# Transformer block with stick-breaking and chunked attention, gated feed-forward and embedding gate

A Trainium2 kernel in Tile, and a series of changes to it. Each change is traced through the code, then its result is given.

The kernel keeps the 256 tokens resident in SBUF and streams every weight matrix in pieces: `load` brings a piece into a `raw` slot through `nc.sync`, `split` cuts it into an F32R high part `hi` and remainder `lo`, and `products` accumulates three products per tile in PSUM. `flush` walks the list `pieces`, calls `prefetch` for loads and splits ahead of the current piece, runs a group's `post` after its last piece, and takes tasks from the deque `tasks` in between. The tasks carry the input transposes, the norms, the attention steps and the residual transposes, and a piece whose `needs` are not in `done` runs tasks until they are. Norm statistics go to `rstd` per token on partitions and to `rbc` per token on columns, and posts multiply by them after the matmul. Tile derives waits from the order in which reads and writes are traced and from the slots of each tag.

## The reference

~~~python
import jax, jax.numpy as jnp
from jax import lax
import numpy as np
D_MODEL = 2048
BATCH = 1
SEQ = 256
DEPTH = 1
CHUNK = 64
HEAD_DIM = 128
N_HEADS_SB = 8
N_HEADS_CA = 8
W_SB = N_HEADS_SB * HEAD_DIM
W_CA = N_HEADS_CA * HEAD_DIM
LEFT_CHUNKS = 8
BAND = (LEFT_CHUNKS + 1) * CHUNK
REL_CLIP = 128
N_REL = REL_CLIP + CHUNK
Q_BLOCK = 128
D_FF = -(-8 * D_MODEL // (3 * 256)) * 256
D_PLE = 256
EPS = 1e-6
NEG = -1e30
IN_COLS = 3 * W_SB + 3 * W_CA + 2 * D_MODEL
kernel_name = "hybrid_stickbreak_chunkrel_block"
def rmsnorm(x, g):
    xf = x.astype(jnp.float32)
    y = xf * lax.rsqrt(jnp.mean(xf * xf, axis=-1, keepdims=True) + EPS)
    return (y * g.astype(jnp.float32)).astype(x.dtype)
def stick_breaking_attention(q, k, v):
    B, S, H, Dh = q.shape
    scale = Dh ** -0.5
    outs = []
    for qb in range(S // Q_BLOCK):
        t0 = qb * Q_BLOCK
        t1 = t0 + Q_BLOCK
        kb = k[:, :t1]
        vb = v[:, :t1]
        z = jnp.einsum('bqhd,bkhd->bhqk', q[:, t0:t1], kb).astype(jnp.float32) * scale
        past = jnp.arange(t1)[None, :] < jnp.arange(t0, t1)[:, None]
        log_keep = jnp.where(past, jax.nn.log_sigmoid(-z), 0.0)
        between = lax.cumsum(log_keep, axis=3, reverse=True) - log_keep
        a = jnp.where(past, jnp.exp(jax.nn.log_sigmoid(z) + between), 0.0)
        outs.append(jnp.einsum('bhqk,bkhd->bqhd', a.astype(v.dtype), vb))
    return jnp.concatenate(outs, axis=1)
def chunked_relpos_attention(q, k, v, rel_bias):
    B, S, H, Dh = q.shape
    nc = S // CHUNK
    pad = LEFT_CHUNKS * CHUNK
    scale = Dh ** -0.5
    kp = jnp.pad(k, ((0, 0), (pad, 0), (0, 0), (0, 0)))
    vp = jnp.pad(v, ((0, 0), (pad, 0), (0, 0), (0, 0)))
    qc = jnp.moveaxis(q.reshape(B, nc, CHUNK, H, Dh), 1, 0)
    s_loc = jnp.arange(BAND)[None, :]
    rel = s_loc - (jnp.arange(CHUNK)[:, None] + pad)
    rel_idx = jnp.clip(rel, -REL_CLIP, CHUNK - 1) + REL_CLIP
    bias = rel_bias.astype(jnp.float32)[:, rel_idx]
    def one_chunk(args):
        c, qblk = args
        start = c * CHUNK
        kb = lax.dynamic_slice_in_dim(kp, start, BAND, axis=1)
        vb = lax.dynamic_slice_in_dim(vp, start, BAND, axis=1)
        valid = (start + s_loc) >= pad
        z = jnp.einsum('bqhd,bkhd->bhqk', qblk, kb).astype(jnp.float32) * scale + bias
        w = jax.nn.softmax(jnp.where(valid, z, NEG), axis=-1)
        return jnp.einsum('bhqk,bkhd->bqhd', w.astype(v.dtype), vb)
    out = lax.map(one_chunk, (jnp.arange(nc), qc))
    return jnp.moveaxis(out, 0, 1).reshape(B, S, H, Dh)
def setup_inputs(seed: int = 0) -> dict:
    key = jax.random.key(seed)
    ks = jax.random.split(key, 16)
    f32 = jnp.float32
    def w(k, shape, fan_in):
        return jax.random.normal(k, shape, f32) * fan_in ** -0.5
    def gain(k, shape):
        return 1.0 + 0.05 * jax.random.normal(k, shape, f32)
    return {
        "x": jax.random.normal(ks[0], (BATCH, SEQ, D_MODEL), f32),
        "p": jax.random.normal(ks[1], (DEPTH, BATCH, SEQ, D_PLE), f32),
        "w_in": w(ks[2], (DEPTH, D_MODEL, IN_COLS), D_MODEL),
        "w_sb_out": w(ks[3], (DEPTH, W_SB, D_MODEL), W_SB),
        "w_ca_out": w(ks[4], (DEPTH, W_CA, D_MODEL), W_CA),
        "w_mix_out": w(ks[5], (DEPTH, D_MODEL, D_MODEL), D_MODEL),
        "rel_bias": 0.3 * jax.random.normal(ks[6], (DEPTH, N_HEADS_CA, N_REL), f32),
        "g_mix": gain(ks[7], (DEPTH, D_MODEL)),
        "g_ffn": gain(ks[8], (DEPTH, D_MODEL)),
        "g_ple": gain(ks[9], (DEPTH, D_MODEL)),
        "g_final": gain(ks[10], (D_MODEL,)),
        "w_ffn_in": w(ks[11], (DEPTH, D_MODEL, 2 * D_FF), D_MODEL),
        "w_ffn_out": w(ks[12], (DEPTH, D_FF, D_MODEL), D_FF),
        "w_ple_in": w(ks[13], (DEPTH, D_PLE, D_MODEL), D_PLE),
        "w_ple_gate": w(ks[14], (DEPTH, D_MODEL, D_MODEL), D_MODEL),
    }
def reference(x, p, w_in, w_sb_out, w_ca_out, w_mix_out, rel_bias, g_mix, g_ffn, g_ple, g_final,
              w_ffn_in, w_ffn_out, w_ple_in, w_ple_gate):
    B, S, _ = x.shape
    splits = [W_SB, 2 * W_SB, 3 * W_SB, 3 * W_SB + W_CA, 3 * W_SB + 2 * W_CA, 3 * W_SB + 3 * W_CA,
              3 * W_SB + 3 * W_CA + D_MODEL]
    for i in range(DEPTH):
        h = rmsnorm(x, g_mix[i])
        proj = h @ w_in[i]
        q_sb, k_sb, v_sb, q_ca, k_ca, v_ca, gate_sb, gate_ca = jnp.split(proj, splits, axis=-1)
        y_sb = stick_breaking_attention(q_sb.reshape(B, S, N_HEADS_SB, HEAD_DIM),
                                        k_sb.reshape(B, S, N_HEADS_SB, HEAD_DIM),
                                        v_sb.reshape(B, S, N_HEADS_SB, HEAD_DIM)).reshape(B, S, W_SB)
        y_ca = chunked_relpos_attention(q_ca.reshape(B, S, N_HEADS_CA, HEAD_DIM),
                                        k_ca.reshape(B, S, N_HEADS_CA, HEAD_DIM),
                                        v_ca.reshape(B, S, N_HEADS_CA, HEAD_DIM),
                                        rel_bias[i]).reshape(B, S, W_CA)
        merged = (jax.nn.sigmoid(gate_sb) * (y_sb @ w_sb_out[i])
                  + jax.nn.sigmoid(gate_ca) * (y_ca @ w_ca_out[i]))
        x = x + merged @ w_mix_out[i]
        h = rmsnorm(x, g_ffn[i])
        g_ff, u_ff = jnp.split(h @ w_ffn_in[i], 2, axis=-1)
        x = x + (jax.nn.silu(g_ff) * u_ff) @ w_ffn_out[i]
        h = rmsnorm(x, g_ple[i])
        x = x + jax.nn.sigmoid(h @ w_ple_gate[i]) * (p[i] @ w_ple_in[i])
    return rmsnorm(x, g_final)
_drawn_inputs = setup_inputs
def setup_inputs(seed=0):
    import zlib
    import numpy as np
    out = dict(_drawn_inputs(seed))
    spreads = {}
    factors = {'g_ple': 7.021}
    for name, (base, spread) in spreads.items():
        noise = np.random.default_rng([zlib.crc32(name.encode()), seed]).standard_normal(out[name].shape)
        drawn = base * np.exp(spread * noise) if base else spread * noise
        out[name] = __import__('jax').numpy.asarray(drawn.astype(out[name].dtype))
    for name, factor in factors.items():
        out[name] = (out[name] * factor).astype(out[name].dtype)
    return out
~~~

## The kernel

This version passes the check below.

~~~python
from collections import deque
from contextlib import ExitStack
import concourse.bass as bass
import concourse.tile as tile
from concourse import mybir
from concourse.masks import make_identity
from concourse._compat import with_exitstack
F32 = mybir.dt.float32
F32R = mybir.dt.float32r
AF = mybir.ActivationFunctionType
ALU = mybir.AluOpType
AX = mybir.AxisListType
PSUM = bass.MemoryType.PSUM
P = 128
S = 256
NT = 2
D = 2048
KD = D // P
HEADS = 8
W = HEADS * P
D_FF = 5632
D_PLE = 256
CHUNK = 64
REL_CLIP = 128
N_REL = REL_CLIP + CHUNK
EPS = 1e-6
NEG = -1e30
SCALE = P**-0.5
NB = 512
FB = 256
FF_BLOCKS = [16, 16, 12]
LOAD_AHEAD = 5
SPLIT_AHEAD = 2
@with_exitstack
def block_kernel(ctx: ExitStack, tc: tile.TileContext, x, p, w_in, w_sb_out, w_ca_out, w_mix_out,
                 rel_bias, g_mix, g_ffn, g_ple, g_final, w_ffn_in, w_ffn_out, w_ple_in, w_ple_gate,
                 out):
    nc = tc.nc
    dma_w = nc.sync
    dma_x = nc.gpsimd
    xr = x[0].rearrange("(t p) d -> p t d", p=P)
    outr = out[0].rearrange("(t p) d -> p t d", p=P)
    cp = ctx.enter_context(tc.tile_pool(name="const", bufs=1))
    wp = ctx.enter_context(tc.tile_pool(name="wts", bufs=1))
    dp = ctx.enter_context(tc.tile_pool(name="dram", bufs=1, space=bass.MemoryType.DRAM))
    ps_mm = ctx.enter_context(tc.tile_pool(name="ps_mm", bufs=4, space=PSUM))
    ps_ax = []
    def aux(name):
        return ps_ax[-1][0].tile([P, ps_ax[-1][1]], F32, tag="ax", name=name)
    nc.scalar.preload_act_table_set("natural_log_exp_and_others")
    def const(name, shape, dt=F32):
        return cp.tile(shape, dt, tag=name, name=name)
    T1 = const("T1", [P, KD, 2, S], F32R)
    T2 = const("T2", [P, KD, 2, S], F32R)
    xT = const("xT", [P, KD, S])
    ident = const("ident", [P, P])
    make_identity(nc, ident)
    ones = const("ones", [P, P])
    nc.gpsimd.memset(ones, 1.0)
    mhalf = const("mhalf", [P, NT])
    nc.gpsimd.memset(mhalf, -0.5)
    pin_d = dp.tile([P, NT, D], F32, tag="pin_d", name="pin_d")
    ext_d = dp.tile([HEADS, P, 384], F32, tag="ext_d", name="ext_d")
    gT = const("gT", [P, 48])
    rbc = const("rbc", [P, S])
    rstd = {n: const(f"rstd_{n}", [P, NT]) for n in ("mix", "ple")}
    sqs = const("sqs", [P, 2, S])
    def square_sum(kt, sq):
        if kt == 0:
            nc.gpsimd.tensor_copy(sqs, sq)
        else:
            nc.gpsimd.tensor_tensor(sqs, sqs, sq, ALU.add)
    def rsqrt(dst, sums, pool, n):
        ms = pool.tile([P, n], F32, tag=f"ms{n}", name="ms")
        nc.vector.tensor_scalar(ms, sums, 1.0 / D, EPS, ALU.mult, ALU.add)
        return nc.gpsimd.tensor_tensor(dst, ms, mhalf[:, 0:1].to_broadcast((P, n)), ALU.pow)
    def norm(n, pool):
        both = sqs[:, 0, :]
        nc.gpsimd.tensor_tensor(both, both, sqs[:, 1, :], ALU.add)
        last = None
        if n in rstd:
            ps = aux("nps")
            for t in range(NT):
                nc.tensor.matmul(ps[:, t : t + 1], both[:, t * P : (t + 1) * P], ones[:, 0:1], start=True, stop=True)
            last = rsqrt(rstd[n], ps[:, :NT], pool, NT)
        if n != "ple":
            ps = aux("rps")
            nc.tensor.matmul(ps[:, :S], ones, both, start=True, stop=True)
            last = rsqrt(rbc, ps[:, :S], pool, S)
        return last
    pieces = []
    tasks = deque()
    done = set()
    def run_task():
        name, fn = tasks.popleft()
        fn()
        if name is not None:
            done.add(name)
    def group(kind, wsrc, n0, kts, lhs, post, needs=lambda kt: None, row0=0, keep=None):
        ncol, nk = (NB, 2) if kind == "row" else (FB, 4)
        g = dict(kind=kind, post=post, lhs=lhs, ps=None, keep=keep)
        kts = list(kts)
        for j in range(0, len(kts), nk):
            part = kts[j : j + nk]
            r = (row0 + j) * P
            pieces.append(dict(
                g=g, kts=part, ncol=ncol, first=j == 0, last=j + nk >= len(kts),
                src=wsrc[r : r + len(part) * P, n0 : n0 + ncol].rearrange("(k p) n -> p k n", p=P),
                needs=[k for k in (needs(kt) for kt in part) if k is not None],
            ))
    def load_x(kt, n):
        cs = slice(kt * P, (kt + n) * P)
        dma_w.dma_start(xt[:, :, cs], xr[:, :, cs])
    def load(pc):
        raw = wp.tile([P, 1024], F32, tag="raw", name="raw", bufs=5)
        pc["raw"] = raw
        n = len(pc["kts"]) * pc["ncol"]
        dst = raw[:, :n].rearrange("p (k n) -> p k n", n=pc["ncol"])
        at = state["loaded"]
        if at == 0:
            for k in range(2):
                if k:
                    load_x(k, 1)
                dma_w.dma_start(dst[:, k, :], pc["src"][:, k, :])
            return
        if at < KD // 2:
            load_x(2 * at, 2)
        dma_w.dma_start(dst, pc["src"])
    def split(pc):
        for k in pc["needs"]:
            while k not in done:
                run_task()
        n = len(pc["kts"]) * pc["ncol"]
        raw = pc.pop("raw")[:, :n]
        if pc["g"]["keep"] is None:
            hi = wp.tile([P, 1024], F32R, tag="hi", name="hi", bufs=3)[:, :n]
            lo = wp.tile([P, 1024], F32R, tag="lo", name="lo", bufs=3)[:, :n]
        else:
            hi, lo = (t[:, pc["kts"][0] * pc["ncol"] :][:, :n] for t in pc["g"]["keep"])
        m = n // 2 if pc is pieces[0] else n
        for c in range(0, n, m):
            nc.scalar.copy(hi[:, c : c + m], raw[:, c : c + m])
            nc.vector.tensor_tensor(lo[:, c : c + m], raw[:, c : c + m], hi.bitcast(F32)[:, c : c + m], ALU.subtract)
        pc["hi"] = hi.rearrange("p (k n) -> p k n", n=pc["ncol"])
        pc["lo"] = lo.rearrange("p (k n) -> p k n", n=pc["ncol"])
    def row_products(ps, lhs, kt, t, hi, lo, a, z):
        xh = lhs[:, kt, 0, t * P : (t + 1) * P]
        xl = lhs[:, kt, 1, t * P : (t + 1) * P]
        nc.tensor.matmul(ps, xh, hi, start=a, stop=False)
        nc.tensor.matmul(ps, xh, lo, start=False, stop=False)
        nc.tensor.matmul(ps, xl, hi, start=False, stop=z)
    def products(pc):
        g = pc["g"]
        if pc["first"]:
            g["ps"] = [ps_mm.tile([P, 512], F32, tag="mm", name=f"mm{t}") for t in range(2)]
        hi, lo, lhs = pc["hi"], pc["lo"], g["lhs"]
        for i, kt in enumerate(pc["kts"]):
            a, z = pc["first"] and i == 0, pc["last"] and i == len(pc["kts"]) - 1
            for t in range(1 if g["keep"] is not None else 2):
                ps = g["ps"][t]
                if g["kind"] == "row":
                    row_products(ps, lhs, kt, t, hi[:, i, :], lo[:, i, :], a, z)
                else:
                    f = slice(t * P, (t + 1) * P)
                    nc.tensor.matmul(ps, hi[:, i, f], lhs[:, kt, :, :].rearrange("p c s -> p (c s)"),
                                     start=a, stop=False)
                    nc.tensor.matmul(ps[:, :S], lo[:, i, f], lhs[:, kt, 0, :], start=False, stop=z)
        del pc["hi"], pc["lo"]
        if pc["last"]:
            g["post"](g["ps"])
            g["ps"] = None
    state = dict(loaded=0, split=0, at=0)
    def prefetch():
        while state["loaded"] < min(len(pieces), state["at"] + LOAD_AHEAD + 1):
            load(pieces[state["loaded"]])
            state["loaded"] += 1
        ahead = 1 if state["at"] < KD // 2 else SPLIT_AHEAD
        while state["split"] < min(len(pieces), state["at"] + ahead + 1):
            split(pieces[state["split"]])
            state["split"] += 1
    def flush(every=1):
        while state["at"] < len(pieces):
            pc = pieces[state["at"]]
            prefetch()
            products(pc)
            state["at"] += 1
            if tasks and state["at"] % every == 0:
                run_task()
    def halves(ps, pool):
        tm = pool.tile([P, S], F32, tag="tm", name="tm", bufs=2)
        nc.scalar.copy(tm, ps[:, S:])
        sm = pool.tile([P, S], F32, tag="sm", name="sm", bufs=2)
        nc.vector.tensor_tensor(sm, ps[:, :S], tm, ALU.add)
        return sm
    def put_split(dst, kt, src):
        nc.scalar.copy(dst[:, kt, 0, :], src)
        nc.vector.tensor_tensor(dst[:, kt, 1, :], src, dst.bitcast(F32)[:, kt, 0, :], ALU.subtract)
    def put_split_gain(dst, kt, src, gain):
        g = gT[:, gain + kt : gain + kt + 1]
        nc.scalar.activation(dst[:, kt, 0, :], src, AF.Identity, scale=g)
        nc.vector.scalar_tensor_tensor(dst[:, kt, 1, :], src, g, dst.bitcast(F32)[:, kt, 0, :],
                                       ALU.mult, ALU.subtract)
    mid_stack = ExitStack()
    mp = mid_stack.enter_context(tc.tile_pool(name="mid", bufs=2))
    start = ExitStack()
    ps_ax.append((start.enter_context(tc.tile_pool(name="ps_st", bufs=4, space=PSUM)), 512))
    sp = start.enter_context(tc.tile_pool(name="start", bufs=1))
    gm = sp.tile([KD, P], F32, tag="gm", name="gm")
    xt = sp.tile([P, NT, D], F32, tag="xt", name="xt")
    pt = sp.tile([P, NT, D_PLE], F32, tag="pt", name="pt")
    dma_x.dma_start(pt, p[0, 0].rearrange("(t p) d -> p t d", p=P))
    gr = sp.tile([2 * KD, P], F32, tag="gr", name="gr")
    for j, gv in enumerate((g_ffn, g_ple)):
        dma_x.dma_start(gr[KD * j : KD * j + KD, :], gv[0].rearrange("(k p) -> k p", p=P))
    pT = sp.tile([P, 2, 2, S], F32R, tag="pT", name="pT")
    def gains(src, c0, n):
        ps = aux("gps")
        nc.tensor.transpose(ps[:, :n], src, ident[:n, :n])
        nc.vector.tensor_copy(gT[:, c0 : c0 + n], ps[:, :n])
    def x_tiles(kt, ps):
        n = ps.shape[1]
        for k in range(n):
            for t in range(NT):
                nc.tensor.transpose(ps[:, k, t * P : (t + 1) * P], xt[:, t, (kt + k) * P : (kt + k + 1) * P], ident)
        for k in range(n):
            g = gT[:, kt + k : kt + k + 1]
            hi = T1[:, kt + k, 0, :]
            if k == 0:
                nc.scalar.activation(hi, ps[:, k, :], AF.Identity, scale=g)
            else:
                nc.vector.tensor_scalar(hi, ps[:, k, :], g, None, ALU.mult)
            nc.vector.scalar_tensor_tensor(T1[:, kt + k, 1, :], ps[:, k, :], g, hi.bitcast(F32),
                                           ALU.mult, ALU.subtract)
            done.add(("hmix", kt + k))
        nc.scalar.copy(xT[:, kt : kt + n, :], ps)
    def x_pair(kt):
        if kt == 0:
            for k in range(2):
                x_tiles(k, ps_mm.tile([P, 512], F32, tag="mm", name="xps")[:, :S].unsqueeze(1))
        else:
            x_tiles(kt, aux("xps").rearrange("p (k n) -> p k n", k=2))
        xk = xT[:, kt : kt + 2, :]
        sq = sp.tile([P, 2, S], F32, tag="sq", name="sq", bufs=2)
        nc.gpsimd.tensor_tensor(sq, xk, xk, ALU.mult)
        square_sum(kt, sq)
    def p_transposes():
        ps = aux("pps")[:, :512].rearrange("p (k s) -> p k s", k=2)
        for k in range(2):
            for t in range(NT):
                nc.tensor.transpose(ps[:, k, t * P : (t + 1) * P], pt[:, t, k * P : (k + 1) * P], ident)
        nc.scalar.copy(pT[:, :, 0, :], ps)
        nc.vector.tensor_tensor(pT[:, :, 1, :], ps, pT.bitcast(F32)[:, :, 0, :], ALU.subtract)
    started = {}
    def mix_norm():
        started["norm"] = norm("mix", sp)
    load_x(0, 1)
    dma_w.dma_start(gm, g_mix[0].rearrange("(k p) -> k p", p=P))
    gains(gm, 0, KD)
    for kt in range(0, KD, 2):
        tasks.append((None, lambda kt=kt: x_pair(kt)))
    tasks.append(("p", p_transposes))
    tasks.append((None, lambda: None))
    tasks.append((None, mix_norm))
    w2 = w_in[0]
    hneed = lambda kt: ("hmix", kt)
    def v_tile():
        return mp.tile([P, NT, NB], F32, tag="v", name="v")
    def scale_v(v, ps):
        for t in range(NT):
            nc.scalar.activation(v[:, t, :], ps[t], AF.Identity, scale=rstd["mix"][:, t : t + 1])
    def pin_post(c):
        def post(ps):
            if c == 0:
                while "v" not in done:
                    run_task()
            st = sp.tile([P, NT, NB], F32, tag="pst", name="pst", bufs=2)
            for t in range(NT):
                nc.scalar.copy(st[:, t, :], ps[t])
            dma_x.dma_start(pin_d[:, :, c * NB : (c + 1) * NB], st)
        return post
    v0 = v_tile()
    group("row", w2, 2 * W, range(KD), T1, lambda ps: tasks.append(("v", lambda: scale_v(v0, ps))), needs=hneed)
    for c in range(4):
        group("row", w_ple_in[0], c * NB, range(2), pT, pin_post(c), needs=lambda kt: "p")
    flush()
    gains(gr, KD, 2 * KD)
    while tasks:
        run_task()
    start.close()
    ps_ax.append((ctx.enter_context(tc.tile_pool(name="ps_ax", bufs=2, space=PSUM)), 1024))
    att = ExitStack()
    ap = att.enter_context(tc.tile_pool(name="att", bufs=2))
    onesr = ap.tile([P, P], F32R, tag="onesr", name="onesr", bufs=1)
    nc.gpsimd.tensor_copy(onesr, ones)
    below = ap.tile([P, P], F32R, tag="below", name="below", bufs=1)
    tri = ap.tile([P, P], F32, tag="e", name="tri", bufs=1)
    nc.gpsimd.affine_select(out=tri, in_=ones, compare_op=ALU.is_gt, fill=0.0, base=0,
                            pattern=[[-1, P]], channel_multiplier=1)
    nc.gpsimd.tensor_copy(below, tri)
    past = ap.tile([P, P], F32, tag="past", name="past", bufs=1)
    nc.gpsimd.affine_select(out=past, in_=ones, compare_op=ALU.is_gt, fill=0.0, base=0,
                            pattern=[[1, P]], channel_multiplier=-1)
    def strictly_past(a):
        for v in (a[:, :512].rearrange("p (b t s) -> p b t s", b=2, t=2)[:, :, 0, :],
                  a[:, 512:].rearrange("p (b s) -> p b s", b=2)):
            nc.vector.tensor_tensor(v, v, past.unsqueeze(1).to_broadcast((P, 2, P)), ALU.mult)
    ext = ap.tile([HEADS, 384], F32, tag="ls", name="ext", bufs=1)
    rb = ap.tile([HEADS, N_REL], F32, tag="rb", name="rb", bufs=1)
    with tc.issue_after(started["norm"].ins):
        dma_x.dma_start(rb, rel_bias[0])
        nc.gpsimd.memset(ext, 0.0)
        nc.gpsimd.tensor_copy(ext[:, 127 : 127 + N_REL], rb)
        nc.gpsimd.tensor_scalar(ext[:, 0:127], ext[:, 0:127], rb[:, 0:1], None, ALU.add)
        nc.gpsimd.tensor_scalar(ext[:, 127 + N_REL :], ext[:, 127 + N_REL :], rb[:, N_REL - 1 :], None, ALU.add)
        dma_x.dma_start(ext_d, ext.unsqueeze(1).to_broadcast((HEADS, P, 384)))
    gates = ap.tile([P, 2, KD, S], F32, tag="gates", name="gates", bufs=1)
    def feat_post(dst, h0, sc, then):
        def post(ps):
            for f in range(2):
                sm = halves(ps[f], mp)
                if sc is None:
                    nc.vector.tensor_tensor(dst[:, h0 + f, :], sm, rbc, ALU.mult)
                else:
                    nc.vector.scalar_tensor_tensor(dst[:, h0 + f, :], sm, sc, rbc, ALU.mult, ALU.mult)
            if then is not None:
                then()
        return post
    def split_y(ps, kt):
        src = ps[:, :512].rearrange("p (k s) -> p k s", k=2)
        nc.scalar.copy(T2[:, kt : kt + 2, 0, :], src)
        nc.vector.tensor_tensor(T2[:, kt : kt + 2, 1, :], src, T2.bitcast(F32)[:, kt : kt + 2, 0, :], ALU.subtract)
        done.add(("y", kt))
        done.add(("y", kt + 1))
    def split_of(*srcs):
        sh = ap.tile([P, 6 * P], F32R, tag="sh", name="sh", bufs=1)
        sl = ap.tile([P, 6 * P], F32R, tag="sl", name="sl", bufs=1)
        c = 0
        for src in srcs:
            shape = list(src.shape[1:])
            n = shape[0] * shape[1] if len(shape) == 2 else shape[0]
            hi, lo = (t[:, c : c + n] for t in (sh, sl))
            hf = hi.bitcast(F32)
            if len(shape) == 2:
                hi, lo, hf = (t.rearrange("p (a b) -> p a b", a=shape[0]) for t in (hi, lo, hf))
            nc.scalar.copy(hi, src)
            nc.vector.tensor_tensor(lo, src, hf, ALU.subtract)
            c += n
        return sh, sl
    def three_products(ps, sh, sl, ws, xs, stop):
        nc.tensor.matmul(ps, sh[:, ws], sh[:, xs], start=True, stop=False)
        nc.tensor.matmul(ps, sh[:, ws], sl[:, xs], start=False, stop=False)
        nc.tensor.matmul(ps, sl[:, ws], sh[:, xs], start=False, stop=stop)
    def weighted_values(v, h, kt, a0, a1):
        sh, sl = split_of(v[:, 0, h * P : (h + 2) * P], a0)
        yp = aux("yp")
        for j in range(2):
            o = j * S
            three_products(yp[:, o : o + S], sh, sl, slice(j * P, (j + 1) * P), slice((j + 1) * S, (j + 2) * S), False)
            nc.tensor.matmul(yp[:, o + P : o + S], v[:, 1, (h + j) * P : (h + j + 1) * P], a1(j), start=False, stop=True)
        split_y(yp, kt)
    def sb_tasks(qT, kT, v, h0):
        st = {}
        N = 6 * P
        def s1(h):
            sh, sl = split_of(kT[:, h : h + 2, :P], qT[:, h : h + 2, :])
            zt = aux("zp")
            for j in range(2):
                three_products(zt[:, j * S : (j + 1) * S], sh, sl, slice(j * P, (j + 1) * P),
                               slice((j + 1) * S, (j + 2) * S), True)
                nc.tensor.matmul(zt[:, 512 + j * P : 512 + (j + 1) * P], kT[:, h + j, P:], qT[:, h + j, P:],
                                 start=True, stop=True)
            z = zt[:, :N]
            e = ap.tile([P, N], F32, tag="e", name="e", bufs=1)
            nc.scalar.activation(e, z, AF.Abs)
            nc.scalar.activation(e, e, AF.Exp, scale=-1.0)
            nc.scalar.activation(e, e, AF.Ln, bias=1.0)
            ls = ap.tile([P, N], F32, tag="ls", name="ls", bufs=1)
            nc.vector.scalar_tensor_tensor(ls, z, 0.0, e, ALU.min, ALU.subtract)
            nc.vector.scalar_tensor_tensor(e, z, 0.0, e, ALU.max, ALU.add)
            strictly_past(e)
            st[h] = ls, *split_of(e)
        def s2(h):
            ls, sh, sl = st[h]
            bt = aux("bt")
            later = bt[:, :512].rearrange("p (j t s) -> p j t s", j=2, t=2)[:, :, 1, :]
            nc.tensor.matmul(bt[:, :512], below, sh[:, :512], start=True, stop=False)
            nc.tensor.matmul(bt[:, :512], below, sl[:, :512], start=False, stop=False)
            nc.tensor.matmul(later, onesr, sh[:, 512:], start=False, stop=False)
            nc.tensor.matmul(later, onesr, sl[:, 512:], start=False, stop=True)
            nc.tensor.matmul(bt[:, 512:N], below, sh[:, 512:], start=True, stop=False)
            nc.tensor.matmul(bt[:, 512:N], below, sl[:, 512:], start=False, stop=True)
            nc.vector.tensor_tensor(ls, ls, bt[:, :N], ALU.subtract)
            nc.scalar.activation(ls, ls, AF.Exp)
            strictly_past(ls)
            st[h] = ls
        def s3(h):
            a = st.pop(h)
            weighted_values(v, h, h0 + h, a[:, :512], lambda j: a[:, 512 + j * P : 512 + (j + 1) * P])
        return s1, s2, s3
    def ca_tasks(qT, kT, v, h0):
        st = {}
        parts = ((1, slice(0, 256)), (0, slice(256, 384)))
        def s1(h):
            bias = ap.tile([P, 2, 256], F32, tag="bias", name="bias")
            for j in range(2):
                src = ext_d[h0 + h + j]
                dma_x.dma_start(bias[:, j, :], bass.AP(tensor=src.tensor, offset=src.offset + 127,
                                                       ap=[[383, P], [1, 256]]))
            nc.gpsimd.memset(bias[0:CHUNK, :, 256 - CHUNK :], NEG)
            sh, sl = split_of(qT[:, h : h + 2, P:], kT[:, h : h + 2, :])
            zt = aux("zp")
            for j in range(2):
                q, k = qT[:, h + j, :], kT[:, h + j, :]
                o = j * 512
                three_products(zt[:, o : o + S], sh, sl, slice(j * P, (j + 1) * P), slice((j + 1) * S, (j + 2) * S), True)
                nc.tensor.matmul(zt[:, o + 256 : o + 384], q[:, :P], k[:, :P], start=True, stop=True)
            z = zt.rearrange("p (j n) -> p j n", j=2)
            zs = ap.tile([P, 2, 384], F32, tag="ls", name="zs", bufs=1)
            mx = ap.tile([P, 2, 2], F32, tag="mx", name="mx")
            sm = ap.tile([P, 2, 2], F32, tag="sums", name="sums")
            for t, sl in parts:
                nc.vector.tensor_tensor(zs[:, :, sl], z[:, :, sl], bias[:, :, 0:256] if t else bias[:, :, 128:256], ALU.add)
                nc.vector.tensor_reduce(out=mx[:, t, :], in_=zs[:, :, sl], op=ALU.max, axis=AX.X, negate=True)
            for t, sl in parts:
                for j in range(2):
                    nc.scalar.activation(zs[:, j, sl], zs[:, j, sl], AF.Exp, bias=mx[:, t, j : j + 1],
                                         accum_out=sm[:, t, j : j + 1])
            nc.vector.reciprocal(sm, sm)
            for t, sl in parts:
                for j in range(2):
                    nc.vector.tensor_scalar(zs[:, j, sl], zs[:, j, sl], sm[:, t, j : j + 1], None, ALU.mult)
            st[h] = zs
        def s2(h):
            zs = st[h]
            tp = aux("wt")
            for j in range(2):
                for b, o in ((2, j * S), (0, j * S + P), (1, 512 + j * P)):
                    nc.tensor.transpose(tp[:, o : o + P], zs[:, j, b * P : (b + 1) * P], ident)
            a = ap.tile([P, 6 * P], F32, tag="e", name="a", bufs=1)
            nc.vector.tensor_copy(a, tp[:, : 6 * P])
            st[h] = a
        def s3(h):
            a = st.pop(h)
            weighted_values(v, h, HEADS + h0 + h, a[:, :512], lambda j: a[:, 512 + j * P : 512 + (j + 1) * P])
        return s1, s2, s3
    def push_attention(s1, s2, s3):
        for s, h in ((s1, 0), (s2, 0), (s3, 0), (s1, 2), (s2, 2), (s3, 2)):
            tasks.append((None, lambda s=s, h=h: s(h)))
    for mixer, make in ((0, sb_tasks), (1, ca_tasks)):
        for b in range(2):
            c0 = mixer * 3 * W + b * NB
            qT = mp.tile([P, 4, S], F32, tag="qT", name="qT")
            kT = mp.tile([P, 4, S], F32, tag="kT", name="kT")
            first = mixer == 0 and b == 0
            v = v0 if first else v_tile()
            if not first:
                group("row", w2, c0 + 2 * W, range(KD), T1, lambda ps, v=v: scale_v(v, ps), needs=hneed)
            for dst, off, sc in ((qT, 0, SCALE), (kT, W, None)):
                for j in range(2):
                    then = None
                    if off and j == 1:
                        then = lambda t=make(qT, kT, v, 4 * b): push_attention(*t)
                    group("feat", w2, c0 + off + j * FB, range(KD), T1, feat_post(dst, 2 * j, sc, then), needs=hneed)
            flush(4)
    def gate_post(m, j):
        def post(ps):
            for f in range(2):
                sm = halves(ps[f], mp)
                nc.vector.tensor_tensor(gates[:, m, 2 * j + f, :], sm, rbc, ALU.mult)
        return post
    for j in range(8):
        for m in range(2):
            group("feat", w2, 6 * W + m * D + j * FB, range(KD), T1, gate_post(m, j), needs=hneed)
    flush(4)
    def out_post(m, j):
        def post(ps):
            gt = gates[:, m, 2 * j : 2 * j + 2, :]
            nc.scalar.activation(gt, gt, AF.Sigmoid)
            for f in range(2):
                kt = 2 * j + f
                sm = halves(ps[f], mp)
                nc.vector.tensor_tensor(gates[:, m, kt, :], sm, gates[:, m, kt, :], ALU.mult)
            if m == 1:
                for kt in (2 * j, 2 * j + 1):
                    mg = gates[:, 0, kt, :]
                    nc.gpsimd.tensor_tensor(mg, mg, gates[:, 1, kt, :], ALU.add)
                    put_split(T1, kt, mg)
        return post
    for j in range(8):
        for m, wo in ((0, w_sb_out), (1, w_ca_out)):
            group("feat", wo[0], j * FB, range(8 * m, 8 * m + 8), T2, out_post(m, j),
                  needs=lambda kt: ("y", kt))
    flush(4)
    while tasks:
        run_task()
    att.close()
    mid_stack.close()
    lp = ctx.enter_context(tc.tile_pool(name="late", bufs=1))
    T3 = lp.tile([P, KD, 2, S], F32R, tag="T3", name="T3")
    x2 = lp.tile([P, NT, D], F32, tag="x2", name="x2")
    gf = lp.tile([P, D], F32, tag="gf", name="gf")
    dma_x.dma_start(gf, g_final.rearrange("(o d) -> o d", o=1).to_broadcast((P, D)))
    def residual_post(j, dst, gain, norm_of):
        def post(ps):
            for f in range(2):
                kt = 2 * j + f
                xk = xT[:, kt, :]
                nc.vector.tensor_tensor(xk, ps[f][:, :S], xk, ALU.add)
                nc.vector.tensor_tensor(xk, ps[f][:, S:], xk, ALU.add)
                if dst is not None:
                    put_split_gain(dst, kt, xk, gain)
            if dst is not None:
                sq = lp.tile([P, 2, S], F32, tag="tg", name="sq", bufs=2)
                nc.scalar.activation(sq, xT[:, 2 * j : 2 * j + 2, :], AF.Square)
                square_sum(2 * j, sq)
                if j == 7:
                    tasks.append((None, lambda: None))
                    tasks.append((None, lambda: norm(norm_of, lp)))
        return post
    for j in range(8):
        group("feat", w_mix_out[0], j * FB, range(KD), T1, residual_post(j, T3, 16, "ffn"))
    flush()
    hold = {}
    def g_post(j):
        def post(ps):
            tg = lp.tile([P, 2, S], F32, tag="tg", name="tg", bufs=2)
            sg = lp.tile([P, 2, S], F32, tag="sg", name="sg", bufs=2)
            for f in range(2):
                sm = halves(ps[f], lp)
                nc.vector.tensor_tensor(tg[:, f, :], sm, rbc, ALU.mult)
            nc.scalar.activation(sg, tg, AF.Sigmoid)
            nc.gpsimd.tensor_tensor(tg, tg, sg, ALU.mult)
            hold[j] = tg
        return post
    def u_post(j, dst, kt0):
        def post(ps):
            tg = hold.pop(j)
            for f in range(2):
                sm = halves(ps[f], lp)
                nc.vector.tensor_tensor(sm, sm, rbc, ALU.mult)
                nc.vector.tensor_tensor(sm, sm, tg[:, f, :], ALU.mult)
                put_split(dst, kt0 + f, sm)
        return post
    k0 = 0
    for blk, nk in enumerate(FF_BLOCKS):
        dst = (T2, T1, T2)[blk]
        for i in range(0, nk, 2):
            j = (k0 + i) // 2
            group("feat", w_ffn_in[0], j * FB, range(KD), T3, g_post(j))
            group("feat", w_ffn_in[0], D_FF + j * FB, range(KD), T3, u_post(j, dst, i))
        last = blk == len(FF_BLOCKS) - 1
        for j in range(8):
            group("feat", w_ffn_out[0], j * FB, range(nk), dst,
                  residual_post(j, T1 if last else None, 32, "ple"), row0=k0)
        k0 += nk
    flush()
    pins = {}
    def x2_chunk(c):
        def fn():
            pi = pins[c] = lp.tile([P, NT, NB], F32, tag="pi", name="pi", bufs=2)
            dma_x.dma_start(pi, pin_d[:, :, c * NB : (c + 1) * NB])
            ps = aux("x2p")
            for t in range(NT):
                for k in range(4):
                    nc.tensor.transpose(ps[:, t * NB + k * P : t * NB + (k + 1) * P],
                                        xT[:, 4 * c + k, t * P : (t + 1) * P], ident)
            nc.scalar.copy(x2[:, :, c * NB : (c + 1) * NB], ps.rearrange("p (t n) -> p t n", t=2))
        return fn
    msq = const("msq", [P, NT, 5])
    rest = const("rest", [P, NT])
    rfin = const("rfin", [P, NT])
    def gated(ps, t, c0, n, q):
        cs = slice(c0, c0 + n)
        pi = pins[c0 // NB][:, t, c0 % NB : c0 % NB + n]
        xc = x2[:, t, cs]
        sg = lp.tile([P, NB], F32, tag="sg", name="sgr", bufs=2)[:, :n]
        nc.scalar.activation(sg, ps, AF.Sigmoid, scale=rstd["ple"][:, t : t + 1])
        nc.vector.tensor_tensor(sg, sg, pi, ALU.mult)
        nc.vector.tensor_tensor(xc, xc, sg, ALU.add)
        jk = lp.tile([P, NB], F32, tag="tg", name="jk", bufs=2)[:, :n]
        nc.vector.scalar_tensor_tensor(jk, xc, 1.0 / D, xc, ALU.mult, ALU.mult,
                                       accum_out=msq[:, t, q : q + 1])
    def with_gain(t, c0, n):
        xc = x2[:, t, c0 : c0 + n]
        nc.vector.tensor_tensor(xc, xc, gf[:, c0 : c0 + n], ALU.mult)
    def sum_rest(t, q):
        nc.vector.tensor_reduce(out=rest[:, t : t + 1], in_=msq[:, t, :q], op=ALU.add, axis=AX.X)
        nc.vector.tensor_scalar(rest[:, t : t + 1], rest[:, t : t + 1], EPS, None, ALU.add)
    def finish(t, q, n):
        r = rfin[:, t : t + 1]
        ms = rest[:, t : t + 1]
        nc.vector.tensor_tensor(ms, ms, msq[:, t, q : q + 1], ALU.add)
        nc.gpsimd.tensor_tensor(r, ms, mhalf[:, t : t + 1], ALU.pow)
        with_gain(t, D - n, n)
        for c in (0, 2, 1, 3):
            xc = x2[:, t, c * NB : (c + 1) * NB]
            if c == 2:
                nc.scalar.activation(xc, xc, AF.Identity, scale=r)
            else:
                nc.vector.tensor_scalar(xc, xc, r, None, ALU.mult)
            dma_w.dma_start(outr[:, t, c * NB : (c + 1) * NB], xc)
    def ple_post(c):
        def post(ps):
            for t in range(NT):
                gated(ps[t], t, c * NB, NB, c)
                with_gain(t, c * NB, NB)
        return post
    keep = [t.rearrange("p k c s -> p (k c s)") for t in (T2, T3)]
    def last_post(ps):
        sum_rest(0, 3)
        gated(ps[0], 0, 3 * NB, NB, 3)
        finish(0, 3, NB)
        hi, lo = (k.rearrange("p (k n) -> p k n", n=NB) for k in keep)
        for u in range(2):
            cs = slice(u * FB, (u + 1) * FB)
            po = ps[1] if u == 0 else ps_mm.tile([P, 512], F32, tag="mm", name="mml")
            for kt in range(KD):
                row_products(po[:, :FB], T1, kt, 1, hi[:, kt, cs], lo[:, kt, cs], kt == 0, kt == KD - 1)
            gated(po[:, :FB], 1, 3 * NB + u * FB, FB, 3 + u)
            if u == 0:
                with_gain(1, 3 * NB, FB)
                sum_rest(1, 4)
        finish(1, 4, FB)
    for c in range(4):
        tasks.append((None, x2_chunk(c)))
    for c in range(3):
        group("row", w_ple_gate[0], c * NB, range(KD), T1, ple_post(c))
    group("row", w_ple_gate[0], 3 * NB, range(KD), T1, last_post, keep=keep)
    flush()
_INS = ['x', 'p', 'w_in', 'w_sb_out', 'w_ca_out', 'w_mix_out', 'rel_bias', 'g_mix', 'g_ffn', 'g_ple',
        'g_final', 'w_ffn_in', 'w_ffn_out', 'w_ple_in', 'w_ple_gate']
def kernel(**inputs):
    import numpy as np
    import concourse.bacc as bacc
    from concourse.bass_utils import run_bass_kernel_spmd
    nc = bacc.Bacc("TRN2", target_bir_lowering=False, num_devices=1)
    arrays, args = {}, []
    for name in _INS:
        a = np.ascontiguousarray(inputs[name])
        arrays[f"in_{name}"] = a
        args.append(nc.dram_tensor(f"in_{name}", a.shape, mybir.dt.from_np(a.dtype), kind="ExternalInput").ap())
    args.append(nc.dram_tensor("out_0", (1, S, D), F32, kind="ExternalOutput").ap())
    with tile.TileContext(nc, schedule_with_timeline_sim=True) as tc:
        block_kernel(tc, *args)
    r = run_bass_kernel_spmd(nc, [arrays], core_ids=[0])
    return r.results[0]["out_0"]
~~~

## The check

Each version is built for the chip and then run in the instruction-level simulator with its race detector on. The run must end, and the outputs must be finite and agree with the reference within bounds. A version can fail by a data race (a PSUM bank conflict among them), a semaphore race, a deadlock, NaN or inf, wrong values, a read of memory that it has not written, or a refusal by the build. The simulator fills memory that was never written with NaN and refuses most reads of bytes that still belong to an earlier tile. Tile gives a tile its slot at its first write; tiles of one tag take their slots in the order in which the code first writes them, while other ready work may be reordered; a deadlock over slots is found when the kernel is built.

## Change 1, to the kernel above

~~~diff
--- before.py
+++ after.py
@@ -29,7 +29,7 @@
 NB = 512
 FB = 256
 FF_BLOCKS = [16, 16, 12]
-LOAD_AHEAD = 5
+LOAD_AHEAD = 4
 SPLIT_AHEAD = 2
 @with_exitstack
 def block_kernel(ctx: ExitStack, tc: tile.TileContext, x, p, w_in, w_sb_out, w_ca_out, w_mix_out,
@@ -63,31 +63,29 @@
     ext_d = dp.tile([HEADS, P, 384], F32, tag="ext_d", name="ext_d")
     gT = const("gT", [P, 48])
     rbc = const("rbc", [P, S])
-    rstd = {n: const(f"rstd_{n}", [P, NT]) for n in ("mix", "ple")}
+    rstd = {n: const(f"rstd_{n}", [P, NT]) for n in ("mix", "ffn", "ple")}
     sqs = const("sqs", [P, 2, S])
     def square_sum(kt, sq):
         if kt == 0:
             nc.gpsimd.tensor_copy(sqs, sq)
         else:
             nc.gpsimd.tensor_tensor(sqs, sqs, sq, ALU.add)
-    def rsqrt(dst, sums, pool, n):
-        ms = pool.tile([P, n], F32, tag=f"ms{n}", name="ms")
-        nc.vector.tensor_scalar(ms, sums, 1.0 / D, EPS, ALU.mult, ALU.add)
-        return nc.gpsimd.tensor_tensor(dst, ms, mhalf[:, 0:1].to_broadcast((P, n)), ALU.pow)
-    def norm(n, pool):
-        both = sqs[:, 0, :]
-        nc.gpsimd.tensor_tensor(both, both, sqs[:, 1, :], ALU.add)
-        last = None
-        if n in rstd:
-            ps = aux("nps")
-            for t in range(NT):
-                nc.tensor.matmul(ps[:, t : t + 1], both[:, t * P : (t + 1) * P], ones[:, 0:1], start=True, stop=True)
-            last = rsqrt(rstd[n], ps[:, :NT], pool, NT)
-        if n != "ple":
-            ps = aux("rps")
-            nc.tensor.matmul(ps[:, :S], ones, both, start=True, stop=True)
-            last = rsqrt(rbc, ps[:, :S], pool, S)
-        return last
+    def norm(n):
+        ps = aux("nps")
+        for t in range(NT):
+            for k in range(2):
+                nc.tensor.matmul(ps[:, t : t + 1], sqs[:, k, t * P : (t + 1) * P], ones[:, 0:1],
+                                 start=k == 0, stop=k == 1)
+        ms = const(f"ms_{n}", [P, NT])
+        nc.vector.tensor_scalar(ms, ps[:, :NT], 1.0 / D, EPS, ALU.mult, ALU.add)
+        return nc.gpsimd.tensor_tensor(rstd[n], ms, mhalf, ALU.pow)
+    def broadcast_rstd(n, pool):
+        dg = pool.tile([P, S], F32, tag="dg", name="dg")
+        for t in range(NT):
+            nc.vector.tensor_scalar(dg[:, t * P : (t + 1) * P], ident, rstd[n][:, t : t + 1], None, ALU.mult)
+        ps = aux("rps")
+        nc.tensor.matmul(ps[:, :S], ones, dg, start=True, stop=True)
+        nc.vector.tensor_copy(rbc, ps[:, :S])
     pieces = []
     tasks = deque()
     done = set()
@@ -112,15 +110,16 @@
         cs = slice(kt * P, (kt + n) * P)
         dma_w.dma_start(xt[:, :, cs], xr[:, :, cs])
     def load(pc):
-        raw = wp.tile([P, 1024], F32, tag="raw", name="raw", bufs=5)
+        raw = wp.tile([P, 1024], F32, tag="raw", name="raw", bufs=4)
         pc["raw"] = raw
         n = len(pc["kts"]) * pc["ncol"]
         dst = raw[:, :n].rearrange("p (k n) -> p k n", n=pc["ncol"])
         at = state["loaded"]
         if at == 0:
             for k in range(2):
-                if k:
-                    load_x(k, 1)
+                load_x(k, 1)
+                if k == 0:
+                    dma_w.dma_start(gm, g_mix[0].rearrange("(k p) -> k p", p=P))
                 dma_w.dma_start(dst[:, k, :], pc["src"][:, k, :])
             return
         if at < KD // 2:
@@ -252,9 +251,8 @@
         nc.vector.tensor_tensor(pT[:, :, 1, :], ps, pT.bitcast(F32)[:, :, 0, :], ALU.subtract)
     started = {}
     def mix_norm():
-        started["norm"] = norm("mix", sp)
-    load_x(0, 1)
-    dma_w.dma_start(gm, g_mix[0].rearrange("(k p) -> k p", p=P))
+        started["norm"] = norm("mix")
+        broadcast_rstd("mix", sp)
     gains(gm, 0, KD)
     for kt in range(0, KD, 2):
         tasks.append((None, lambda kt=kt: x_pair(kt)))
@@ -500,6 +498,10 @@
     x2 = lp.tile([P, NT, D], F32, tag="x2", name="x2")
     gf = lp.tile([P, D], F32, tag="gf", name="gf")
     dma_x.dma_start(gf, g_final.rearrange("(o d) -> o d", o=1).to_broadcast((P, D)))
+    def norm_task(n):
+        norm(n)
+        if n == "ffn":
+            tasks.append((None, lambda: broadcast_rstd(n, lp)))
     def residual_post(j, dst, gain, norm_of):
         def post(ps):
             for f in range(2):
@@ -515,7 +517,7 @@
                 square_sum(2 * j, sq)
                 if j == 7:
                     tasks.append((None, lambda: None))
-                    tasks.append((None, lambda: norm(norm_of, lp)))
+                    tasks.append((None, lambda: norm_task(norm_of)))
         return post
     for j in range(8):
         group("feat", w_mix_out[0], j * FB, range(KD), T1, residual_post(j, T3, 16, "ffn"))
~~~

The mean-square reduction becomes one `norm` filling `rstd` plus a `broadcast_rstd` that builds `rbc` from a diagonal, `raw` drops to four slots with `LOAD_AHEAD` 4, and the first `x` and `g_mix` loads move into `load`. Two things are to be checked: whether `broadcast_rstd` writes `rbc` before every post that reads it, and whether `gm` is written before `gains` transposes it.

`rbc` is read by `feat_post`, `gate_post`, `g_post` and `u_post`. `mix_norm` calls `broadcast_rstd("mix", sp)`, and the loop `while tasks:` before `start.close()` empties the queue ahead of the first `feat` group. For the second norm, `norm_task` runs after the first piece of the feed-forward `flush()` and its `broadcast_rstd` after the second, while `g_post(0)` belongs to the fourth. Those reads are in order.

`gm` has one writer, and it now stands in `load` under `if at == 0:`. Only `prefetch` calls `load`, and only `flush` calls `prefetch`. `gains(gm, 0, KD)` is called directly, before the first `flush()`. The transpose into `aux("gps")` is therefore traced first and the transfer second, so Tile sees a write after a read and holds the DMA behind the transpose.

No write of `gm` precedes that read, and no pool has closed by then that could have left data in its bytes. The simulator has NaN in all 16 rows, and the transpose fills all 16 columns of `ps[:, :n]` with it, which `gT` would hand on to `T1`.

Verdict: it produces NaN or inf.

Result: the version produced NaN or inf.

~~~text
NonfiniteError: gps_104 has 2048 nan elements, 100%
~~~

## Change 2, to the kernel above

~~~diff
--- before.py
+++ after.py
@@ -29,7 +29,7 @@
 NB = 512
 FB = 256
 FF_BLOCKS = [16, 16, 12]
-LOAD_AHEAD = 5
+LOAD_AHEAD = 4
 SPLIT_AHEAD = 2
 @with_exitstack
 def block_kernel(ctx: ExitStack, tc: tile.TileContext, x, p, w_in, w_sb_out, w_ca_out, w_mix_out,
@@ -63,31 +63,29 @@
     ext_d = dp.tile([HEADS, P, 384], F32, tag="ext_d", name="ext_d")
     gT = const("gT", [P, 48])
     rbc = const("rbc", [P, S])
-    rstd = {n: const(f"rstd_{n}", [P, NT]) for n in ("mix", "ple")}
+    rstd = {n: const(f"rstd_{n}", [P, NT]) for n in ("mix", "ffn", "ple")}
     sqs = const("sqs", [P, 2, S])
     def square_sum(kt, sq):
         if kt == 0:
             nc.gpsimd.tensor_copy(sqs, sq)
         else:
             nc.gpsimd.tensor_tensor(sqs, sqs, sq, ALU.add)
-    def rsqrt(dst, sums, pool, n):
-        ms = pool.tile([P, n], F32, tag=f"ms{n}", name="ms")
-        nc.vector.tensor_scalar(ms, sums, 1.0 / D, EPS, ALU.mult, ALU.add)
-        return nc.gpsimd.tensor_tensor(dst, ms, mhalf[:, 0:1].to_broadcast((P, n)), ALU.pow)
-    def norm(n, pool):
-        both = sqs[:, 0, :]
-        nc.gpsimd.tensor_tensor(both, both, sqs[:, 1, :], ALU.add)
-        last = None
-        if n in rstd:
-            ps = aux("nps")
-            for t in range(NT):
-                nc.tensor.matmul(ps[:, t : t + 1], both[:, t * P : (t + 1) * P], ones[:, 0:1], start=True, stop=True)
-            last = rsqrt(rstd[n], ps[:, :NT], pool, NT)
-        if n != "ple":
-            ps = aux("rps")
-            nc.tensor.matmul(ps[:, :S], ones, both, start=True, stop=True)
-            last = rsqrt(rbc, ps[:, :S], pool, S)
-        return last
+    def norm(n):
+        ps = aux("nps")
+        for t in range(NT):
+            for k in range(2):
+                nc.tensor.matmul(ps[:, t : t + 1], sqs[:, k, t * P : (t + 1) * P], ones[:, 0:1],
+                                 start=k == 0, stop=k == 1)
+        ms = const(f"ms_{n}", [P, NT])
+        nc.vector.tensor_scalar(ms, ps[:, :NT], 1.0 / D, EPS, ALU.mult, ALU.add)
+        return nc.gpsimd.tensor_tensor(rstd[n], ms, mhalf, ALU.pow)
+    def broadcast_rstd(n, pool):
+        dg = pool.tile([P, S], F32, tag="dg", name="dg")
+        for t in range(NT):
+            nc.vector.tensor_scalar(dg[:, t * P : (t + 1) * P], ident, rstd[n][:, t : t + 1], None, ALU.mult)
+        ps = aux("rps")
+        nc.tensor.matmul(ps[:, :S], ones, dg, start=True, stop=True)
+        nc.vector.tensor_copy(rbc, ps[:, :S])
     pieces = []
     tasks = deque()
     done = set()
@@ -112,15 +110,16 @@
         cs = slice(kt * P, (kt + n) * P)
         dma_w.dma_start(xt[:, :, cs], xr[:, :, cs])
     def load(pc):
-        raw = wp.tile([P, 1024], F32, tag="raw", name="raw", bufs=5)
+        raw = wp.tile([P, 1024], F32, tag="raw", name="raw", bufs=4)
         pc["raw"] = raw
         n = len(pc["kts"]) * pc["ncol"]
         dst = raw[:, :n].rearrange("p (k n) -> p k n", n=pc["ncol"])
         at = state["loaded"]
         if at == 0:
             for k in range(2):
-                if k:
-                    load_x(k, 1)
+                load_x(k, 1)
+                if k == 0:
+                    dma_w.dma_start(gm, g_mix[0].rearrange("(k p) -> k p", p=P))
                 dma_w.dma_start(dst[:, k, :], pc["src"][:, k, :])
             return
         if at < KD // 2:
@@ -252,7 +251,8 @@
         nc.vector.tensor_tensor(pT[:, :, 1, :], ps, pT.bitcast(F32)[:, :, 0, :], ALU.subtract)
     started = {}
     def mix_norm():
-        started["norm"] = norm("mix", sp)
+        started["norm"] = norm("mix")
+        broadcast_rstd("mix", sp)
     load_x(0, 1)
     dma_w.dma_start(gm, g_mix[0].rearrange("(k p) -> k p", p=P))
     gains(gm, 0, KD)
@@ -500,6 +500,10 @@
     x2 = lp.tile([P, NT, D], F32, tag="x2", name="x2")
     gf = lp.tile([P, D], F32, tag="gf", name="gf")
     dma_x.dma_start(gf, g_final.rearrange("(o d) -> o d", o=1).to_broadcast((P, D)))
+    def norm_task(n):
+        norm(n)
+        if n == "ffn":
+            tasks.append((None, lambda: broadcast_rstd(n, lp)))
     def residual_post(j, dst, gain, norm_of):
         def post(ps):
             for f in range(2):
@@ -515,7 +519,7 @@
                 square_sum(2 * j, sq)
                 if j == 7:
                     tasks.append((None, lambda: None))
-                    tasks.append((None, lambda: norm(norm_of, lp)))
+                    tasks.append((None, lambda: norm_task(norm_of)))
         return post
     for j in range(8):
         group("feat", w_mix_out[0], j * FB, range(KD), T1, residual_post(j, T3, 16, "ffn"))
~~~

`norm` now fills only `rstd`, `broadcast_rstd` spreads it into `rbc`, `raw` and `LOAD_AHEAD` become 4, and `load` issues the first `x` and `g_mix` transfers in addition to the existing ones. Two things are to be checked: whether the repeated writes of `gm` and `xt` are ordered against their readers, and whether `broadcast_rstd("ffn")` fills `rbc` before the first `g_post` reads it.

`gm` is written before `gains(gm, 0, KD)`, read by that call's transpose, and written again in `load` when `at == 0`. The second write is traced after the read, so Tile makes it wait for the transpose, and nothing reads `gm` later. Block 0 of `xt` is written twice by `load_x(0, 1)` with the same bytes. `x_pair(0)` runs from `split` of piece 0, after the loads of that `prefetch`, so its transposes wait for the second write, which waits for the first.

`residual_post` at `j == 7` appends an empty task and then `norm_task`. The last piece of that `flush()` takes the empty one. In the next `flush()`, `norm_task` runs after piece one and its `broadcast_rstd` after piece two. A `feat` group over 16 tiles has four pieces, so `g_post(0)` reads `rbc` after its `tensor_copy`; `ones` times the diagonal `dg` puts each token's `rstd` in its column.

Each `flush` opens with five loads for four `raw` slots. The fifth waits on the first piece's `split`, which uses nothing of the fifth.

Verdict: it passes the check.

Result: the version passed the check.

## Change 3, on top of change 2

~~~diff
--- before.py
+++ after.py
@@ -117,9 +117,8 @@
         at = state["loaded"]
         if at == 0:
             for k in range(2):
-                load_x(k, 1)
-                if k == 0:
-                    dma_w.dma_start(gm, g_mix[0].rearrange("(k p) -> k p", p=P))
+                if k:
+                    load_x(k, 1)
                 dma_w.dma_start(dst[:, k, :], pc["src"][:, k, :])
             return
         if at < KD // 2:
@@ -378,17 +377,20 @@
             nc.vector.scalar_tensor_tensor(ls, z, 0.0, e, ALU.min, ALU.subtract)
             nc.vector.scalar_tensor_tensor(e, z, 0.0, e, ALU.max, ALU.add)
             strictly_past(e)
-            st[h] = ls, *split_of(e)
+            sh = ap.tile([P, N], F32R, tag="sh", name="sh", bufs=1)
+            sl = ap.tile([P, N], F32R, tag="sl", name="sl", bufs=1)
+            nc.scalar.copy(sh, e)
+            nc.vector.tensor_tensor(sl, e, sh.bitcast(F32), ALU.subtract)
+            st[h] = ls, sh, sl
         def s2(h):
             ls, sh, sl = st[h]
             bt = aux("bt")
-            later = bt[:, :512].rearrange("p (j t s) -> p j t s", j=2, t=2)[:, :, 1, :]
-            nc.tensor.matmul(bt[:, :512], below, sh[:, :512], start=True, stop=False)
-            nc.tensor.matmul(bt[:, :512], below, sl[:, :512], start=False, stop=False)
-            nc.tensor.matmul(later, onesr, sh[:, 512:], start=False, stop=False)
-            nc.tensor.matmul(later, onesr, sl[:, 512:], start=False, stop=True)
-            nc.tensor.matmul(bt[:, 512:N], below, sh[:, 512:], start=True, stop=False)
-            nc.tensor.matmul(bt[:, 512:N], below, sl[:, 512:], start=False, stop=True)
+            nc.tensor.matmul(bt[:, 0:512], below, sh[:, 0:512], start=True, stop=False)
+            nc.tensor.matmul(bt[:, 0:512], below, sl[:, 0:512], start=False, stop=True)
+            nc.tensor.matmul(bt[:, 512:N], below, sh[:, 512:N], start=True, stop=False)
+            nc.tensor.matmul(bt[:, 512:N], below, sl[:, 512:N], start=False, stop=False)
+            nc.tensor.matmul(bt[:, 512:N], onesr, sh[:, 256:512], start=False, stop=False)
+            nc.tensor.matmul(bt[:, 512:N], onesr, sl[:, 256:512], start=False, stop=True)
             nc.vector.tensor_tensor(ls, ls, bt[:, :N], ALU.subtract)
             nc.scalar.activation(ls, ls, AF.Exp)
             strictly_past(ls)
~~~

The repeated first `x` and `g_mix` loads leave `load`, and stick-breaking `s1` and `s2` build `sh`/`sl` inline and apply the `onesr` products to different columns. Two things are to be checked: whether `gm` and block 0 of `xt` are still written before their readers, and whether the `onesr` products add each head's later-key sums to the `bt` columns of its earlier keys.

`load_x(0, 1)` and the `g_mix` transfer still stand before `gains(gm, 0, KD)`. The transpose of `gm` follows its write, and `x_pair(0)` runs from the first `split`, after block 0 of `xt` is written. Both reads hold.

`s1` is unchanged in how it fills `zt`. Columns 0:512 hold, for each head j, early keys against queries 0:128 and then early keys against queries 128:256. Columns 512:768 hold late keys against late queries, 128 per head. `e`, `sh` and `sl` inherit that layout. An early key seen by a late query needs the sum over all late keys, so columns 128:256 and 384:512 of `bt` must receive `onesr` times columns 512:768.

The new lines apply `onesr` to `sh[:, 256:512]` and write `bt[:, 512:N]`. Columns 256:512 are both early-key blocks of head 1, so head 0's late keys receive another head's sums, and head 1's receive sums over earlier keys. Columns 128:256 and 384:512 receive only `below`. The weights in `ls` are then wrong for every late query that has a late key before it, so tokens 129 to 255 come out wrong; query 128 has no such key, and `strictly_past` clears its late-key column.

Verdict: it gives wrong values.

Result: the version gave wrong values.

~~~text
output 0 (1, 256, 2048): relative error 3.410e-01 (under 2e-2 is asked for); farthest at (0, 184, 999): 0.52358078956604 for -2.3730063438415527
~~~

## Change 4, on top of change 2

~~~diff
--- before.py
+++ after.py
@@ -117,9 +117,8 @@
         at = state["loaded"]
         if at == 0:
             for k in range(2):
-                load_x(k, 1)
-                if k == 0:
-                    dma_w.dma_start(gm, g_mix[0].rearrange("(k p) -> k p", p=P))
+                if k:
+                    load_x(k, 1)
                 dma_w.dma_start(dst[:, k, :], pc["src"][:, k, :])
             return
         if at < KD // 2:
~~~

Inside `load`, the first piece no longer issues `load_x(0, 1)` or the `g_mix` transfer, and keeps only `load_x(1, 1)` with its weight transfers. Two things are to be checked: whether column block 0 of `xt` is still written before `x_tiles` transposes it, and whether `gm` is still written before `gains` reads it.

`load_x(0, 1)` stands before `gains(gm, 0, KD)` and copies columns 0 to 127 of both token tiles into `xt`. In `load`, piece 0 issues `load_x(1, 1)` and pieces 1 to 7 issue `load_x(2 * at, 2)`, so each of the 16 blocks is written once. `x_pair(0)` is popped by `split` of piece 0, whose `needs` are `("hmix", 0)` and `("hmix", 1)`, and `prefetch` calls `load` for that piece first. The transposes are traced after both writes, and Tile makes them wait on the transfers. The Trainium skill, on the page "DMA: Bandwidth & Descriptors", states that the full semaphore increment means the data has landed.

`gm` is filled whole, 16 rows of 128, by the transfer on the line above `gains(gm, 0, KD)`, and the transpose is traced after it. The transfer removed from `load` came after that read, and no later line reads `gm`: `x_tiles` takes its gains from columns 0 to 15 of `gT`. Both places keep a write ahead of every read.

Verdict: it passes the check.

Result: the version passed the check.

## Change 5, to the kernel above

~~~diff
--- before.py
+++ after.py
@@ -112,7 +112,7 @@
         cs = slice(kt * P, (kt + n) * P)
         dma_w.dma_start(xt[:, :, cs], xr[:, :, cs])
     def load(pc):
-        raw = wp.tile([P, 1024], F32, tag="raw", name="raw", bufs=5)
+        raw = wp.tile([P, 1024], F32, tag="raw", name="raw", bufs=4)
         pc["raw"] = raw
         n = len(pc["kts"]) * pc["ncol"]
         dst = raw[:, :n].rearrange("p (k n) -> p k n", n=pc["ncol"])
~~~

The `raw` tag goes from five slots to four, while `LOAD_AHEAD` stays at 5. Two things are to be checked: whether each `load` that waits for a `raw` slot waits only on a `split` that can run without that load, and whether the `load_x` transfers queued on `nc.sync` around such a wait still reach `xt` for the `x_pair` tasks that those splits need.

At step a `prefetch` loads through piece a + 5, and with four slots that piece takes the slot of piece a + 1. At the start of each `flush` six loads are traced before any split, so the fifth and sixth wait for the splits of the first two. Such a split reads its own `raw`, loaded four pieces earlier, and writes `hi` and `lo`, whose three slots are freed by the products of a piece three back. The tasks that `needs` may run never read `raw`. Nothing in the split uses the waiting load, and Tile may place that ready work while the transfer waits.

`load` of piece k issues `load_x(2 * at, 2)` before its own weight transfer, for pieces 1 to 7. In the traced order this `load_x` stands behind weight transfers only through piece k - 1, and that one waits on the split of piece k - 5. `x_pair` for `split` of piece k therefore leans only on splits with a smaller index. The chain ends at splits 0, 1 and 2, whose pieces are in the first four slots, and no circle closes.

Verdict: it passes the check.

Result: the version passed the check.

## Change 6, to the kernel above

~~~diff
--- before.py
+++ after.py
@@ -29,7 +29,7 @@
 NB = 512
 FB = 256
 FF_BLOCKS = [16, 16, 12]
-LOAD_AHEAD = 5
+LOAD_AHEAD = 4
 SPLIT_AHEAD = 2
 @with_exitstack
 def block_kernel(ctx: ExitStack, tc: tile.TileContext, x, p, w_in, w_sb_out, w_ca_out, w_mix_out,
~~~

`LOAD_AHEAD` goes from 5 to 4, so `prefetch` issues weight loads one piece less far ahead, with `raw` still at five slots. Two things are to be checked: whether every `load_x` is issued before the `x_pair` task that transposes its columns of `xt`, and whether every piece is loaded into `raw` before `split` takes it.

`load` of piece k issues the `load_x` for blocks 2k and 2k + 1, with block 0 written before `gains`. At step 0 `prefetch` loads pieces 0 to 4, and the splits of pieces 0 and 1 then run `x_pair(0)` and `x_pair(2)`. After the products of step a, `run_task` pops `x_pair(2a + 4)`, whose columns belong to piece a + 2. Loads have reached piece a + 4 by then, for example piece 6 when `x_pair(8)` runs after step 2. Each transpose is traced at least two pieces behind its `load_x`, and Tile makes it wait for that transfer.

`prefetch` runs its load loop before its split loop. Loads go through piece a + 4, and splits through a + 1 or, with `SPLIT_AHEAD`, a + 2, both capped by `len(pieces)`. `pc.pop("raw")` therefore always finds the tile that `load` stored. Five slots cover pieces a to a + 4, and piece a + 4 takes the slot of piece a - 1, whose split was traced in an earlier step.

Verdict: it passes the check.

Result: the version passed the check.
